# A change to a kernel

A Trainium2 kernel in raw Bass. Each change is traced through the code before it is run; then its result is given, and at the end why.

## The inputs

From the reference program:

~~~python
D_MODEL = 1024
BATCH = 1
SEQ = 256
DEPTH = 2
GRID_W = 64
CTX_LEN = 256
N_MIXERS = 2
N_ATTN_LAYERS = (DEPTH + 1) // 2
N_HGRN_LAYERS = DEPTH // 2
EPS = 1e-6
HEAD_DIM = 64
N_HEADS = D_MODEL // HEAD_DIM
N_KV_HEADS = 4
GROUP = N_HEADS // N_KV_HEADS
WINDOW = 128
BLOCK = 128
ROPE_THETA = 10000.0
ATTN_IN_W = (N_HEADS + 2 * N_KV_HEADS) * HEAD_DIM
HG_EXPAND = 128
HG_HEADS = D_MODEL // HG_EXPAND
HG_DK = HG_EXPAND
HG_DV = D_MODEL // HG_HEADS
HG_DF = HG_HEADS * HG_DK
HG_CHUNK = 32
HG_SPLITS = [HG_DF, 2 * HG_DF, 3 * HG_DF, 3 * HG_DF + D_MODEL]
HG_IN_W = 3 * HG_DF + 2 * D_MODEL
D_FF = 2816
CONV_W = 3
DEPTH_2 = 1
DIL_GROUPS = ((128, 1), (512, 4), (2048, 16))
DIL_HEADS = 4
DIL_WIDTH = len(DIL_GROUPS) * DIL_HEADS * HEAD_DIM
DIL_OUT = DIL_HEADS * HEAD_DIM
SWA_Q_HEADS = 16
SWA_KV_HEADS = 2
SWA_REP = SWA_Q_HEADS // SWA_KV_HEADS
SWA_WINDOW = 128
SWA_Q_WIDTH = SWA_Q_HEADS * HEAD_DIM
SWA_KV_WIDTH = SWA_KV_HEADS * HEAD_DIM
ATTN_BLOCK = 128
TOP_K = 4
def setup_inputs(seed=0):
    out = dict(first_inputs(seed))
    for name, value in second_inputs(seed + 1).items():
        if name != "x":
            out[name + "_2"] = value
    return out
def setup_inputs(seed=0):
    import zlib
    import numpy as np
    out = dict(_drawn_inputs(seed))
    spreads = {}
    factors = {'attn_q_gain': 8.0,
     'attn_k_gain': 6.031,
     'attn_sink': 8.0,
     'ffn_conv_b': 3.255,
     'sinks_2': 4.396,
     'b_gate_2': 8.0,
     'b_up_2': 8.0,
     'b_down_2': 6.51,
     'ln2_b_2': 2.842,
     'hgrn_o_gain': 2.685,
     'hgrn_lb_logits': 2.745,
     'router_b_2': 3.153}
    for name, (base, spread) in spreads.items():
        noise = np.random.default_rng([zlib.crc32(name.encode()), seed]).standard_normal(out[name].shape)
        drawn = base * np.exp(spread * noise) if base else spread * noise
        out[name] = __import__('jax').numpy.asarray(drawn.astype(out[name].dtype))
    for name, factor in factors.items():
        out[name] = (out[name] * factor).astype(out[name].dtype)
    return out
~~~

## The kernel

This version passes the check below. Parts that the changes do not touch are left out, as marked.

~~~python
from contextlib import ExitStack
import numpy as np
import concourse.bass as bass
from concourse import mybir
ALU = mybir.AluOpType
ACT = mybir.ActivationFunctionType
AX = mybir.AxisListType.X
F32 = mybir.dt.float32
F32R = mybir.dt.float32r
I32 = mybir.dt.int32
U8 = mybir.dt.uint8
P = 128
D = 1024
KC = D // P
SEQ, CTX = 256, 256
TOK = SEQ + CTX
NT, XT = TOK // P, SEQ // P
HD = 64
# ... lines 19 to 24 left out
E = 32
SLOTS = 64
UNIT = 4096
RING = 3
PASSES = -(-SEQ // SLOTS)
ITEMS = E * (PASSES - 1)
ALPHA = 2.0 ** 0.25
BANKS = 8
CONST = {}
def _lay():
    at = 0
# ... lines 36 to 53 left out
def constants():
    c = np.zeros((P, NCONST), np.float32)
    def put(name, v):
        at, n = CONST[name]
# ... lines 58 to 70 left out
    far = np.float32(1e33)
# ... lines 72 to 89 left out
def program(nc, a, out):
    with ExitStack() as ctx:
        def sb(name, shape, dt=F32):
            return ctx.enter_context(nc.sbuf_tensor(name, shape, dt))
        def sem(name):
            return ctx.enter_context(nc.semaphore(name))
        PS = [ctx.enter_context(nc.psum_tensor(f"bank{i}", [P, 512], F32)) for i in range(BANKS)]
        ring_at = -(-nc.sbuf_base // 32) * 32
        ring = sb("ring", [P, RING, UNIT])
        arena_at = -(-nc.sbuf_base // 32) * 32
        arena = sb("arena", [P, 80 * 256])
        xr_at = -(-nc.sbuf_base // 32) * 32
        xr = sb("xr", [P, NT, D])
        hT_at = -(-nc.sbuf_base // 32) * 32
        hT = sb("hT", [P, KC, TOK])
# ... lines 105 to 107 left out
        modp = sb("modp", [P, 2, 512])
# ... lines 109 to 134 left out
        ident = C("ident")
        def region(at, *shape):
            n = int(np.prod(shape))
            assert at + n <= 80 * 256, (at, n)
            v = arena[:, at:at + n]
            if len(shape) == 1:
                return v
            names = "abcd"[:len(shape)]
            return v.rearrange(f"p ({' '.join(names)}) -> p {' '.join(names)}",
                               **{k: s for k, s in zip(names, shape)})
# ... lines 145 to 223 left out
        rv = region(2048, NT, D)
        rg = region(6144, XT, D)
# ... lines 226 to 230 left out
        ro = region(18432, XT, D)
# ... lines 232 to 238 left out
        gb2 = region(9472, 8, SEQ)
        wide_p = nc.alloc_sbuf_tensor_at("wide_p", [P, 2, 6 * SEQ], F32, offset=modp_at)
        P2 = [wide_p[:, 0, :], wide_p[:, 1, :], region(11520, 6 * SEQ)]
# ... lines 242 to 255 stand in the diff
        sg = region(M0 + 2048, 512)
# ... lines 257 to 289 stand in the diff
        group, reader, nth = {}, [], []
        seen = {"act": 0, "dve": 0}
        def add(key, who):
            assert key not in group, key
            group[key] = len(reader)
# ... lines 295 to 297 left out
        units, unit_no = [], {}
        def stream(key, *pieces):
            unit_no[key] = len(units)
# ... lines 301 to 303 left out
        def ring_col(s, lo, n):
            return ring[:, s, :].rearrange("p (k n) -> p k n", k=KC)[:, :, lo:lo + n]
        def ring_row(s, n):
            return ring[:, s, 0:n * D].rearrange("p (k n) -> p k n", k=n)
# ... lines 308 to 331 left out
        ALL, XS = range(NT), range(XT)
# ... lines 333 to 393 left out
        rks = {(0, 0): hT[:, 0:4, :], (1, 0): hT[:, 4:8, :], (0, 1): rk,
               (1, 1): heads4(gb[:, 2:4, :].rearrange("p a b -> p (a b)"))}
        rfs = {(0, 0): heads4(xr[:, XT:NT, :].rearrange("p a b -> p (a b)")), (1, 0): last_sums,
               (0, 1): heads4(ring[:, RING - 1, 0:4 * TOK]), (1, 1): heads4(ring[:, RING - 1, 4 * TOK:8 * TOK])}
        SCANS = [(0, 0), (1, 0), (0, 1), (1, 1)]
# ... lines 399 to 591 left out
        slot_of, before_load, landed = [], [], []
# ... lines 593 to 611 left out
        unit_landed = [sem(f"unit_landed{i}") for i in range(RING)]
        units_used = sem("units_used")
        psum_ready = sem("psum_ready")
# ... lines 615 to 662 left out
        gate_landed, up_landed, down_landed = ([[sem(f"moe_{kind}_landed_{parity}_{half}") for half in ("first", "second")]
# ... lines 664 to 669 left out
        ht_ready, hhT_ready, gd_ready, yg_ready, sums_closed = (
            sem("hiddent_closed"), sem("hhT_ready"), sem("down_closed"), sem("yg_ready"), sem("token_sums_closed"))
        y_runs_ready, gates_ready, gate_closed_t, gateT_ready, bd_landed = (
            sem("y_runs_ready"), sem("gates_ready"), sem("gates_turned"), sem("gateT_ready"),
            sem("down_bias_landed"))
        gates_read, far_taken = sem("gates_read"), sem("far_sums_taken")
        gate_half_used, up_half_used, down_half_used = (
            sem("gate_half_used"), sem("up_half_used"), sem("down_half_used"))
# ... lines 678 to 682 left out
        def helpers(eng, own, name):
            count, got, last = {}, {}, [-1]
            def do(ins, s=own, n=1):
                count[s.name] = count.get(s.name, 0) + n
                ins.then_inc(s, n)
                eng.wait_ge(s, count[s.name])
            def signal(s):
                count[s.name] = count.get(s.name, 0) + 1
                eng.sem_inc(s, 1)
# ... lines 692 to 694 left out
            def take(key):
                g = group[key]
                assert reader[g] == name and g > last[0], key
                last[0] = g
                eng.wait_ge(psum_ready, g + 1)
                return PS[g % BANKS]
            def pe_past(key):
                eng.wait_ge(psum_ready, group[key] + 1)
            return do, signal, await_next, take, pe_past
        block = ctx.enter_context(nc.Block())
        def expert_half(sp, name, e, turn, j, landed):
            w = a[name][0][bass.ds(e, 1)]
            if name == "w_down_2":
                src = w.rearrange("e (j p c) n -> p (e j) (c n)", j=2, p=P)[:, j, :]
# ... lines 709 to 752 stand in the diff
            expert_weights(sp, "w_gate_2", e, 0, gate_landed[q])
            expert_weights(sp, "w_up_2", e, 0, up_landed[q])
            expert_weights(sp, "w_down_2", e, 0, down_landed[q])
        def far_item(eng, j):
            return eng.value_load(fari[0:1, bass.ds(j, 1)], min_val=0, max_val=E - 1)
        def far_count(eng):
            return eng.value_load(npairs[0:1, 0:1], min_val=0, max_val=ITEMS // 2)
        def further(eng, n, body):
            with eng.If(n > 0):
                with eng.Fori(0, n) as p:
                    body(p)
        def moe_sync(sp):
# ... lines 765 to 773 stand in the diff
                    far_expert(sp, far_item(sp, 2 * p + q), 2 * p + q + E, q)
            further(sp, far_count(sp), far_units)
            for n, t in enumerate(reversed(XS)):
                for h in range(2):
                    sp.wait_ge(out_ready, 2 * n + h + 1)
                    sp.dma_start(out[0, t * P:(t + 1) * P, h * 512:(h + 1) * 512], xr[:, t, h * 512:(h + 1) * 512])\
                        .then_inc(stored, 16)
            sp.wait_ge(stored, 64)
        def low_part(eng, l, fc, g, then):
            s = slot_of[unit_no[("up", l, fc // 2)]]
# ... lines 784 to 787 left out
        def _(pool):
            steps = [0]
            def do(ins, s=None):
                if s is None:
                    s = pool_step
                    steps[0] += 1
                    ins.then_inc(s, 1)
                    pool.wait_ge(s, steps[0])
                else:
                    ins.then_inc(s, 1)
# ... lines 798 to 807 left out
            def grow_keys(b):
                for n in range(MASKED):
                    h = LEVELS[n]
                    for d in range(2):
                        pool.wait_ge(psum_ready, group["lev", b, n, d] + 1)
# ... lines 813 to 824 left out
            pool.wait_ge(psum_ready, group[unit_end[HG_UNITS[-1]]] + 1)
# ... lines 826 to 830 left out
            for t in XS:
                pool.wait_ge(y_ready, 2 * t + 2)
                pool.tensor_copy(y_runs[:, t, :, :], xr[:, t, :].rearrange("p (q c) -> p c q", c=8))\
                    .then_inc(y_runs_ready, 1)
        @block.sync
        def _(sp):
            def tokens():
                sp.dma_start(xr[:, 0:XT, :], a["x"][0].rearrange("(t p) d -> p t d", p=P)).then_inc(x_landed, 16)
            def context():
                sp.dma_start(xr[:, XT:NT, :], a["ctx"][0].rearrange("(t p) d -> p t d", p=P)).then_inc(ctx_landed, 16)
            def constants():
                lo, hi = CONST["ident"][0], CONST["selb"][0]
                sp.dma_start(const[:, lo:hi], a["const"][:, lo:hi]).then_inc(params_landed, 16)
                sp.dma_start(rows[:, :], a["rows"].partition_broadcast(P)).then_inc(params_landed, 16)
            def score_masks():
                for lo, hi in ((0, CONST["ident"][0]), (CONST["selb"][0], NCONST)):
# ... lines 847 to 849 left out
            def gate_biases():
                for g in range(2):
                    sec = a["ada_b"][0][(2 + 3 * g) * D:(3 + 3 * g) * D]
                    for row in (2 * g, 2 * g + 1):
                        sp.dma_start(gb[:, row, :], sec.partition_broadcast(P)).then_inc(rows_landed, 16)
            early = {1: (constants,), 3: (context,), 6: (score_masks, level_masks), 7: (gate_biases,)}
            sp.dma_start(cols[:, :], a["cols"]).then_inc(cols_landed, 16)
            tokens()
# ... lines 858 to 863 stand in the diff
                        sp.wait_ge(w_low, before_load[n][1])
                if n == unit_no[("w2", 4)]:
                    sp.wait_ge(psum_ready, group[("first2", 1, 1)] + 1)
                    for i, name in enumerate(("ln1_g_2", "ln1_b_2", "ln2_g_2", "ln2_b_2")):
                        sp.dma_start(gb[:, i, :], a[name][0].partition_broadcast(P)).then_inc(ln_landed, 16)
                if n == unit_no[("wo2", 1)]:
                    sp.wait_ge(psum_ready, group[("pa", 3)] + 1)
                    sp.dma_start(down_bias, a["b_down_2"][0]).then_inc(bd_landed, 16)
# ... lines 872 to 874 left out
                for dst, src in pieces:
                    sp.dma_start(dst(slot_of[n]), src).then_inc(unit_landed[slot_of[n]], 16)
                if n == unit_no[("ada", 1, 4)]:
                    sp.wait_ge(gates_read, 1)
                    for g, row in ((0, 0), (1, 1)):
                        sec = a["ada_b"][1][(2 + 3 * g) * D:(3 + 3 * g) * D]
# ... lines 881 to 883 left out
        def _(pe):
# ... lines 885 to 894 left out
            def close(ins, key):
                assert group[key] == closed[0], (key, group[key], closed[0])
                closed[0] += 1
                ins.then_inc(psum_ready, 1)
# ... lines 899 to 908 left out
            def mm(o, l, r, start, stop):
                return pe.matmul(o, l, r, start=start, stop=stop)
# ... lines 911 to 950 left out
            def pair(tag, v):
                for t in range(2 * v, 2 * v + 2):
                    await_next(xn_ready)
                    for q in range(4):
                        key = ("pair", tag, v, q)
                        ps = bank(key) if t % 2 == 0 else PS[group[key] % BANKS]
                        for c in range(2):
                            k = 2 * q + c
                            m = mm(ps[:, c * SEQ + t % 2 * P:c * SEQ + t % 2 * P + P], xr[:, t, k * P:(k + 1) * P],
                                   diag[:, t, :], True, True)
                        if t % 2:
                            close(m, key)
# ... lines 963 to 992 left out
            def ffn(l, T):
# ... lines 994 to 1017 left out
                def down(u, t, h, chunks=None):
# ... lines 1019 to 1280 left out
            for b in range(2):
# ... lines 1282 to 1303 left out
                pe.wait_ge(freed["dve"], nth[group["lev", b, MASKED - 1, 1]])
                pe.wait_ge(freed["act"], nth[group["lev", b, NL, 1]])
# ... lines 1306 to 1481 left out
            def keep_clock(ps, n, at=0):
                for _ in range(n):
                    mm(ps[:, at:at + 384], ident, C("ident", 0, 384), True, True)
            def turn_y(t):
                for h in range(2):
                    await_next(y_ready)
                    ps = bank(("turn", "y2", t, h))
                    for i in range(4):
                        m = pe.transpose(ps[:, i * P:(i + 1) * P], xr[:, t, (4 * h + i) * P:(4 * h + i + 1) * P], ident)
                    close(m, ("turn", "y2", t, h))
            def logits(t, ps):
# ... lines 1493 to 1499 stand in the diff
                    mixed_out(b, t)
            turn_y(0)
# ... lines 1502 to 1506 left out
            ps = bank(("rank",))
            keep_clock(ps, 2, at=128)
            await_next(route_ready)
            mm(ps[:, 0:E], C("before"), chosen[:, 0, :], True, True)
            mm(ps[:, E:2 * E], C("ones"), chosen[:, 0, :], True, False)
            mm(ps[:, E:2 * E], C("before"), chosen[:, 1, :], False, True)
            mm(ps[:, 2 * E:3 * E], C("ones"), chosen[:, 0, :], True, False)
            close(mm(ps[:, 2 * E:3 * E], C("ones"), chosen[:, 1, :], False, True), ("rank",))
            pe.wait_ge(freed["dve"], nth[-1])
            BG, BU = PS[0], PS[1]
            BX, BS = PS[2:4], PS[2]
            BH, BD = BG, BU
            SUM = [[PS[4 + 2 * t + h] for h in range(2)] for t in XS]
            def gather():
                for k in range(KC):
                    for t in XS:
                        m = mm(BX[k // 4][:, k % 4 * P:(k % 4 + 1) * P], y_runs[:, t, k, :], sel[:, t, :],
# ... lines 1524 to 1526 left out
            def turn_sel():
                for q in range(2):
                    for t in XS:
                        m = pe.transpose(BS[:, (2 * q + t) * P:(2 * q + t + 1) * P], selg[:, q, t, :], ident)
                m.then_inc(gt_ready, 1)
            def combine(q, closed=None):
                for t in reversed(XS):
                    for h in range(2):
                        m = mm(SUM[t][h][:, :], selgT[64 * h:64 * h + 64, q, t, :], yg[64 * h:64 * h + 64, :],
# ... lines 1536 to 1545 stand in the diff
                        pe.wait_ge(xg_ready, 2 * p + 1 + k // 4)
# ... lines 1547 to 1553 stand in the diff
                return m
            def bias_times(q, out, row, opens):
                for f in range(2):
                    m = mm(out[64 * f:64 * f + 64, :], bias_row[row:row + E, q, :],
                           bias[row:row + E, f * 512:(f + 1) * 512], opens, not opens)
                return m
            def gate_and_up(p, q, i, turn):
                weights_times(p, q, BG, halves(turn, GATE_AT), gate_landed, gate_half_used, True)
                pe.wait_ge(bias_row_ready, 2 * (p + 1))
                pe.wait_ge(yg_ready, i + 1)
                bias_times(q, BG, 0, False).then_inc(gg_ready, 1)
                bias_times(q, BU, E, True)
                weights_times(p, q, BU, halves(turn, UP_AT), up_landed, up_half_used, False).then_inc(gu_ready, 1)
            def turn_hidden(i):
                pe.wait_ge(hh_ready, i + 1)
                for c in range(4):
                    m = pe.transpose(BH[:, c * P:(c + 1) * P], hh[:, c * P:(c + 1) * P], ident)
                m.then_inc(ht_ready, 1)
            def down(p, q, turn):
                i = 2 * p + q
                places = halves(turn, DOWN_AT)
                pe.wait_ge(hhT_ready, i + 1)
                for k in range(KC):
                    if k % 4 == 0:
# ... lines 1578 to 1584 stand in the diff
                m.then_inc(gd_ready, 1)
            def biases():
                pe.wait_ge(gateT_ready, 1)
# ... lines 1588 to 1594 stand in the diff
                gate_and_up(p, 0, i, 2 * turn)
                if first:
                    biases()
                else:
                    combine(1)
                pe.wait_ge(selg_ready, 4 * (p + 1))
                turn_sel()
                turn_hidden(i)
                down(p, 0, 2 * turn)
                if last:
                    add_tokens()
                gate_and_up(p, 1, i + 1, 2 * turn + 1)
                pe.wait_ge(selgT_ready, p + 1)
                if not last:
                    pe.wait_ge(sel_ready, 4 * (p + 2))
                    gather()
                combine(0)
                turn_hidden(i + 1)
                down(p, 1, 2 * turn + 1)
            keep_clock(SUM[1][1], 2)
            pe.wait_ge(sel_ready, 4)
            pe.wait_ge(y_runs_ready, 2)
# ... lines 1617 to 1630 stand in the diff
            pair(E // 2 - 1, E // 2 - 1, last=True)
            pe.wait_ge(yg_ready, E + 1)
            combine(1, sums_closed)
            def far_pair(p):
# ... lines 1635 to 1637 left out
                for q in range(2):
                    i = 2 * p + q + E
                    gate_and_up(n, q, i, 0)
# ... lines 1641 to 1647 stand in the diff
                        turn_sel()
                    turn_hidden(i)
                    down(n, q, 0)
                    pe.wait_ge(yg_ready, i + 2)
# ... lines 1652 to 1654 left out
        def _(act):
            do, signal, await_next, take, pe_past = helpers(act, act_step, "act")
            F = freed["act"]
            def ada(l, blk):
                ps = take(("adap", l, blk))
                do(act.activation(modp[:, ada_turn[l, blk], :], ps[:, :], ACT.Copy), F)
                signal(modp_ready)
            def std(n, width, eps="eps6"):
                await_next(ss_ready)
                do(act.activation(stat[:, n:n + width], stat[:, n:n + width], ACT.Sqrt, bias=C(eps)[:, 0:1],
                                  scale=1.0 / {1: D, 4: HD, 64: HD, 8: P}[width]), std_ready)
# ... lines 1666 to 1671 left out
            def split_pair(tag, v, l, i, high, high_sem, low_sem):
                tok = slice(v * SEQ, (v + 1) * SEQ)
                for q in range(4):
                    n = lows[low_sem.name] = lows.get(low_sem.name, -1) + 1
                    if q % 2 == 0:
# ... lines 1677 to 1679 left out
                        for c in range(2):
                            k, cut = 2 * q + c, slice(c * SEQ, (c + 1) * SEQ)
                            do(act.activation(modp[:, 0, cut], ps[:, cut], ACT.Identity,
                                              bias=modT[:, l, 24 * i + k, v:v + 1], scale=coef[:, l, i, k, v:v + 1]),
# ... lines 1684 to 1686 left out
                    do(act.activation(high[:, 2 * q:2 * q + 2, tok],
                                      modp[:, q % 2, :].rearrange("p (k c) -> p k c", k=2), ACT.Copy), high_sem)
# ... lines 1689 to 1717 left out
            def ffn(l, T):
# ... lines 1719 to 1747 left out
                for u in range(1, (FC + 3) // 4):
                    m = min(4, FC - 4 * u)
                    if u >= 2:
                        act.wait_ge(units_used, unit_done[unit_no[("down", l, u - 2)]][1])
# ... lines 1752 to 1787 left out
            for t in ALL:
# ... lines 1789 to 1791 left out
                for k in range(4):
                    do(act.activation(hT[:, k, tok], ps[:, k * P:(k + 1) * P], ACT.Identity,
                                      bias=modT[:, 0, k, v:v + 1], scale=coef[:, 0, 0, k, v:v + 1]),
# ... lines 1795 to 1913 left out
            def take_half(j):
# ... lines 1915 to 1921 left out
                elif z:
                    for t in (ALL if key[0] == "hv" else XS):
# ... lines 1924 to 1927 left out
                        else:
                            do(act.activation(rg[cut], ps[:, :], ACT.Silu), F)
                            signal(rg_ready)
            def forget(d, b, z):
                for i in (2 * z, 2 * z + 1):
                    h = 4 * b + i
                    do(act.activation(rfs[d, b][:, i, :], rks[d, b][:, i, :], ACT.Identity,
                                      bias=stat[:, 160 + h:161 + h], scale=stat[:, 168 + h:169 + h]), forget_ready)
# ... lines 1936 to 1941 left out
            square_sum(3)
            half_high(1)
# ... lines 1944 to 1955 stand in the diff
                signal(kd_turned)
            def take_state(b, d):
# ... lines 1958 to 1961 left out
            def take_level(b, n, d):
# ... lines 1963 to 1967 left out
                act.wait_ge(freed["dve"], nth[group["lev", b, MASKED - 1, 1]])
# ... lines 1969 to 2096 left out
            for i in range(STEPS2):
                if 0 < i <= len(U2):
                    u = U2[i - 1]
                    n, st, pr = keys2(u), stats2(i - 1), P2[(i - 1) % 3]
                    heads, w = (4, n) if u[0] == "b" else (2, 3 * n)
# ... lines 2102 to 2148 left out
            def ln_root(t):
                st = stat[:, 8 * t:8 * t + 4]
                await_next(ln_spread)
                do(act.activation(st[:, 3:4], st[:, 1:2], ACT.Sqrt, bias=C("eps5")[:, 0:1]), std_ready)
            def root_table():
                do(act.activation(tst[:, 8:9], C("eps5"), ACT.Sqrt))
# ... lines 2155 to 2161 stand in the diff
            for t in XS:
                ln_root(t)
                take_y(t)
            await_next(route_max)
            for t in XS:
                do(act.activation(gate[:, t, :], lgx[:, t, 0:E], ACT.Exp, bias=tst[:, t:t + 1]),
                   gate_exp if t else act_step)
            def take_gather(n):
                for j in range(2):
                    act.wait_ge(gx_ready, 2 * n + j + 1)
                    act.activation(xg[:, 4 * j:4 * j + 4, :], PS[2 + j][:, :].rearrange("p (k s) -> p k s", k=4),
                                   ACT.Copy).then_inc(xg_ready, 1)
            def take_sel():
                act.activation(selgT[:, :, :, :], PS[2][:, :].rearrange("p (q t c) -> p q t c", q=2, t=2), ACT.Copy)\
# ... lines 2176 to 2179 left out
            def take_item(i):
                act.wait_ge(ht_ready, i + 1)
                act.activation(hhT[:, :, :], PS[0][:, :].rearrange("p (c s) -> p c s", c=4), ACT.Copy)\
                    .then_inc(hhT_ready, 1)
                act.wait_ge(gd_ready, i + 1)
                act.activation(yg[:, :], PS[1][:, :], ACT.Copy).then_inc(yg_ready, 1)
            def pair(p, last=False):
                i = 2 * p
                gate_sigmoid(i)
                act.wait_ge(gt_ready, p + 1)
                take_sel()
                take_item(i)
                gate_sigmoid(i + 1)
                if not last:
                    take_gather(p + 1)
# ... lines 2195 to 2201 stand in the diff
            far_pairs = far_count(act)
            pair(E // 2 - 1, last=True)
            def far_pair(p):
# ... lines 2205 to 2217 left out
        def _(dve):
            do, signal, await_next, take, pe_past = helpers(dve, dve_step, "dve")
# ... lines 2220 to 2421 left out
            def turned(ps, n, w, t, o, tmp):
                heads = n // HD
                halves = lambda v: v.rearrange("p (h z c) -> p h z c", z=2, c=16)
# ... lines 2425 to 2554 left out
            def hg_low(j):
                key, z = HALVES[j]
                s = slot_of[unit_no[key]]
# ... lines 2558 to 2561 left out
            for t in ALL:
# ... lines 2563 to 2566 left out
                for h in range(2):
                    gated_add(("down", 0, t, h), h, t, GATE[(0, 1)])
                signal(res_ready)
            split_pair("h1", 0, 1, 0, hx_high, hx_low, hx_high_ready, hx_low_ready)
            inverse_norm(2)
            inverse_norm(3)
# ... lines 2573 to 2586 stand in the diff
                    do(dve.tensor_tensor_scan(v, v, C("ones", 0, 1).broadcast_to((P, SEQ)), 1.0, ALU.mult, ALU.mult))
                lo = SEQ + d
                o = k[:, heads, lo:lo + SEQ - 1]
# ... lines 2590 to 2597 stand in the diff
                v = rg[:, t, :].rearrange("p (h c) -> p h c", h=HG)
                do(TT(v, v, ROW("og").unsqueeze(1).broadcast_to((P, HG, P)), ALU.mult))
            def grow_queries(b, n, d):
# ... lines 2601 to 2605 left out
                if MASKED <= n < NL:
                    late, early = late_early(decay(d, b, n), 1, d)
                    seen = late_early(rks[d, b][:, :, 0:SEQ], h, d)[1]
                    do(TT(seen, seen, late.broadcast_to((P, 4, SEQ // (2 * h), h)), ALU.mult), coarse_k_grown)
            def keep_diagonal(b):
                for t in XS:
                    ps = take(("diag", b, t))[:, :].rearrange("p (i c) -> p i c", i=4)
                    do(TT(rA[:, t, :, :], ps, ident.unsqueeze(1).broadcast_to((P, 4, P)), ALU.mult), F)
# ... lines 2614 to 2807 left out
            def mix(t, h, ps):
                cut = (slice(None), t, slice(h * 512, (h + 1) * 512))
                do(STT(out=acc[cut], in0=xr[cut], scalar=ALPHA, in1=ps[:, :], op0=ALU.mult, op1=ALU.add), F)
# ... lines 2811 to 2814 left out
            def ln_apply(t, g, halves, after):
                st = stat[:, 8 * t:8 * t + 4]
                for h in range(2):
                    cut = slice(h * 512, (h + 1) * 512)
                    o = xr[:, t, cut]
                    do(STT(out=o, in0=halves[h], scalar=st[:, 0:1], in1=gb[:, g, cut], op0=ALU.subtract, op1=ALU.mult))
                    if h == 0:
# ... lines 2822 to 2829 stand in the diff
            dve.wait_ge(ln_landed, 64)
            for b in range(2):
                for t in XS:
                    mix(t, b, take(("wo2", b, t)))
# ... lines 2834 to 2838 left out
            do(TT(lgx[:, :, 0:E], ps[:, 0:2 * E].rearrange("p (t e) -> p t e", t=2),
                  ROW("rb").unsqueeze(1).broadcast_to((P, 2, E)), ALU.add), F)
            for t in XS:
                do(dve.max(out=top[:, t, :], in_=lgx[:, t, :]))
            do(dve.tensor_scalar(tst[:, 0:2], top[:, :, 0], -1.0, None, ALU.mult), route_max)
            do(dve.memset(top[:, :, 4:8], -3e38))
            for t in XS:
# ... lines 2846 to 2851 stand in the diff
            do(dve.reciprocal(tst[:, 2:4], tst[:, 2:4]))
            do(TT(gate[:, :, :], gate[:, :, :], tst[:, 2:4].unsqueeze(2).broadcast_to((P, 2, E)), ALU.mult), gates_ready)
            for j, v in enumerate((chosen, gate)):
                do(dve.tensor_copy(table[:, 0:E, 2 * j + 2:2 * j + 4], v[:, 0:2, :].rearrange("p t e -> p e t")))
            ps = take(("rank",))
            do(dve.tensor_copy(table[:, 0:E, 0:2], ps[:, 0:2 * E].rearrange("p (t e) -> p e t", t=2)))
            do(dve.tensor_copy(rank[:, :, :], ps[:, 0:3 * E].rearrange("p (t e) -> p t e", t=3)), F)
# ... lines 2859 to 2881 left out
            def hidden(i, link):
                dve.wait_ge(gg_ready, i + 1)
                dve.tensor_scalar(hm[:, :], PS[0][:, :], 7.0, None, ALU.min).then_inc(hm_ready, 1)
# ... lines 2885 to 2891 left out
            def pair(p, last=False):
                i = 2 * p
                link, n = chain(LINK0 + p * LINKS)
                hidden(i, link)
                if not last:
                    dve.wait_ge(gx_ready, 2 * (p + 1))
                    link(dve.tensor_copy(cur[:, :, :], table[:, bass.ds(i + 2, 2), :]))
                    select_tokens()
                hidden(i + 1, link)
                if not last:
                    select_biases()
                    dve.wait_ge(gt_ready, p + 1)
                    select_gates()
                assert n[0] == LINKS - last
# ... lines 2906 to 2999 left out
~~~

## The check

Each version is built for the chip and then run in the instruction-level simulator with its race detector on. The run must end, and the outputs must be finite and agree with the reference within bounds. A version can fail by a data race, a semaphore race, a deadlock, NaN or inf, wrong values, a read of memory that it has not written, or a refusal by the build. The simulator fills memory that was never written with NaN and refuses most reads of bytes that still belong to an earlier tile. The race detector takes semaphore waits and drains, with what follows from them, as order. Queue order serves between TensorE's matmuls and transposes, except in the row-tile case below; on another engine it does not order a compute instruction's write after an earlier compute instruction's read, whatever the distance. It also counts as data races, when nothing orders them, two engines on one PSUM bank and 32-partition quadrant, reads included; two matmuls from different row tiles of one tiling mode into one bank and quadrant; and two Pool instructions in which different Q7 cores both read or both write the same 16 partitions, the cores being counted from each operand's start partition. A wait on an engine's compute instruction covers its earlier compute instructions. Most reads of SBUF or PSUM bytes last written under another tensor's name are refused, padding included.

## Change 1, to the kernel above

~~~diff
--- before.py
+++ after.py
@@ -242,14 +242,24 @@
         PT2 = region(13056, 2, 512)
         freed_w = nc.alloc_sbuf_tensor_at("freed_w", [P, 2, UNIT], F32, offset=xr_at + 4 * XT * D)
         assert hT_at == xr_at + 4 * NT * D and gb_at == hT_at + 4 * KC * TOK and UNIT * 2 == XT * D + KC * TOK + 2 * D
+        hT_place = nc.alloc_sbuf_tensor_at("hT_place", [P, UNIT], F32, offset=hT_at)
+        sides = freed_w[:, :, :].rearrange("p a (z n) -> p (a z) n", z=2)[:, 0:4:3, :]
         ninth = nc.alloc_sbuf_tensor_at("ninth", [P, UNIT], F32, offset=spare_at)
         assert spare_at + 4 * UNIT <= const_at + 4 * CONST["ident"][0]
-        half_place = [ring[:, 0, :], ninth[:, :], ring[:, 2, :], region(0, UNIT), ring[:, 1, :], region(UNIT, UNIT),
-                      region(2 * UNIT, UNIT), freed_w[:, 0, :], freed_w[:, 1, :]]
+        LAST = 80 * 256 - UNIT // 2
+        tenth = nc.alloc_sbuf_tensor_at("tenth", [P, UNIT], F32, offset=arena_at + 4 * LAST)
+        assert arena_at + 4 * (LAST + UNIT) == xr_at + 4 * XT * D
+        half_place = [hT_place[:, :], ring[:, 0, :], ninth[:, :], region(LAST - UNIT, UNIT), ring[:, 2, :],
+                      region(0, UNIT), ring[:, 1, :], region(UNIT, UNIT), sides, tenth[:, :]]
+        PLACES = len(half_place)
         GATE_AT, UP_AT, DOWN_AT = 0, 2, 4
         def halves(e, at):
-            return [half_place[(6 * e + at + j) % 9] for j in range(2)]
-        M0 = (6 - RING) * UNIT
+            return [half_place[(6 * e + at + j) % PLACES] for j in range(2)]
+        def chunk(place, c):
+            if len(place.shape) == 3:
+                return place[:, c // 2, c % 2 * D:c % 2 * D + D]
+            return place[:, c * D:(c + 1) * D]
+        M0 = 2 * UNIT
         xg = region(M0, KC, 2 * SLOTS)
         hm = region(M0 + 1024, 512)
         um = region(M0 + 1536, 512)
@@ -257,33 +267,35 @@
         hh = region(M0 + 2560, 512)
         hhT = region(M0 + 3072, 4, P)
         yg = region(M0 + 3584, 512)
-        bias = region(M0 + 4096, D)
         lists = last_e[:, :, :].rearrange("p a b -> p (a b)")
-        rw = region(M0 + 5120, KC, E)
-        sel = region(M0 + 5376, XT, 2 * SLOTS)
-        selg = region(M0 + 5632, 2, XT, P)
-        selgT = region(M0 + 6144, 2, XT, P)
+        sel = region(M0 + 4096, XT, 2 * SLOTS)
+        selg = region(M0 + 4352, 2, XT, P)
+        selgT = region(M0 + 4864, 2, XT, P)
         table = lists[:, 0:(E + 2) * 7].rearrange("p (e c) -> p e c", c=7)
         cur = lists[:, 256:270].rearrange("p (q c) -> p q c", q=2)
         bias_row = lists[:, 512:512 + 2 * SLOTS].rearrange("p (q c) -> p q c", q=2)
-        lgx = region(M0 + 6872, 2, 40)
-        top = region(M0 + 6952, 2, 8)
-        pick = region(M0 + 6968, 2, 40)
-        gate = region(M0 + 7048, 2, E)
-        chosen = region(M0 + 7112, 2, E)
-        rank = region(M0 + 7176, 3, E)
-        extra = region(M0 + 7272, 2, E)
-        far = region(M0 + 7336, 3, ITEMS + 2)
-        fari = region(M0 + 7630, ITEMS + 2).bitcast(I32)
-        npairs = region(M0 + 7728, 1).bitcast(I32)
-        tst = region(M0 + 7730, 16)
-        gateT = region(M0 + 7746, 256)
-        down_bias = modp[0:E, :, :].rearrange("p a b -> p (a b)")
-        alpha = rw[:, :, :].rearrange("p k e -> p (k e)")[:, 0:P]
+        far = region(M0 + 5376, 3, ITEMS + 2)
+        fari = region(M0 + 5670, ITEMS + 2).bitcast(I32)
+        npairs = region(M0 + 5768, 1).bitcast(I32)
+        assert M0 + 5770 + 6 * E <= LAST - UNIT
+        chosen = region(M0 + 3072, 2, E)
+        rank = region(M0 + 3136, 3, E)
+        gate_wide = region(M0 + 5770, 2, 3 * E)
+        gate = gate_wide[:, :, 2 * E:3 * E]
+        lgx = region(M0 + 3328, 2, 40)
+        top = region(M0 + 3408, 2, 8)
+        pick = region(M0 + 3424, 2, 40)
+        extra = region(M0 + 3504, 2, E)
+        tst = region(M0 + 3568, 16)
+        gateT = region(M0 + 3584, 256)[2 * E:3 * E, :]
+        rw = region(M0 + 3840, KC, E)
+        yT = region(LAST, KC, SEQ)
+        bias = modp[:, :, :].rearrange("p a b -> p (a b)")
+        down_bias = bias[2 * E:3 * E, :]
+        alpha = region(M0 + 5964, P)
         y_runs = xn[:, :, :].rearrange("p t (c q) -> p t c q", c=8)
         WIDE = (ITEMS + 2) // 2
         wide = region(M0 + 1024, WIDE * E).rearrange("p (j e) -> p j e", e=E)
-        junk = region(M0 + 2048, D)
         acc = xr[:, XT:NT, :]
         assert xn_at == modp_at + 4 * 1024
         NL = len(LEVELS)
@@ -709,44 +721,47 @@
             else:
                 src = w.rearrange("e (p j c) n -> p (e j) (c n)", j=2, p=P)[:, j, :]
             at = {"w_gate_2": GATE_AT, "w_up_2": UP_AT, "w_down_2": DOWN_AT}[name]
-            sp.dma_start(halves(turn, at)[j], src).then_inc(landed[j], 16)
+            place = halves(turn, at)[j]
+            if len(place.shape) == 3:
+                src = src.rearrange("p (z n) -> p z n", z=2)
+            sp.dma_start(place, src).then_inc(landed[j], 16)
         def expert_weights(sp, name, e, turn, landed):
             for j in range(2):
                 expert_half(sp, name, e, turn, j, landed)
         def first_experts(sp):
+            expert_half(sp, "w_up_2", 0, 0, 1, up_landed[0])
             sp.wait_ge(SEM[owner[0][0]], owner[0][1])
-            expert_weights(sp, "w_gate_2", 0, 0, gate_landed[0])
+            expert_half(sp, "w_gate_2", 0, 0, 1, gate_landed[0])
+            expert_half(sp, "w_up_2", 0, 0, 0, up_landed[0])
             for row, name in ((0, "b_gate_2"), (E, "b_up_2")):
                 sp.dma_start(bias[row:row + E, :], a[name][0]).then_inc(bias_landed, 16)
             sp.wait_ge(SEM[owner[2][0]], owner[2][1])
             sp.wait_ge(psum_ready, group[("wo2", 0, 1)] + 1)
-            expert_weights(sp, "w_up_2", 0, 0, up_landed[0])
+            expert_weights(sp, "w_down_2", 0, 0, down_landed[0])
             sp.wait_ge(SEM[owner[1][0]], owner[1][1])
             sp.wait_ge(psum_ready, group[("wo2", 1, 1)] + 1)
-            expert_weights(sp, "w_down_2", 0, 0, down_landed[0])
-            expert_half(sp, "w_gate_2", 1, 1, 0, gate_landed[1])
+            expert_weights(sp, "w_gate_2", 1, 1, gate_landed[1])
             sp.wait_ge(psum_ready, group[("route",)] + 1)
-            expert_half(sp, "w_gate_2", 1, 1, 1, gate_landed[1])
             expert_half(sp, "w_up_2", 1, 1, 0, up_landed[1])
+            sp.wait_ge(y_runs_ready, 2)
+            expert_half(sp, "w_up_2", 1, 1, 1, up_landed[1])
             sp.wait_ge(gate_half_used, 1)
-            expert_half(sp, "w_up_2", 1, 1, 1, up_landed[1])
+            expert_half(sp, "w_down_2", 1, 1, 0, down_landed[1])
             sp.wait_ge(gg_ready, 1)
-            expert_half(sp, "w_down_2", 1, 1, 0, down_landed[1])
-            sp.wait_ge(up_half_used, 1)
             expert_half(sp, "w_down_2", 1, 1, 1, down_landed[1])
         def next_expert(sp, e, turn):
             gate, up, down = gate_landed[turn % 2], up_landed[turn % 2], down_landed[turn % 2]
+            sp.wait_ge(up_half_used, e - 1)
+            expert_half(sp, "w_gate_2", e, turn, 0, gate)
             sp.wait_ge(gu_ready, e - 1)
-            expert_half(sp, "w_gate_2", e, turn, 0, gate)
+            expert_half(sp, "w_gate_2", e, turn, 1, gate)
             sp.wait_ge(down_half_used, e - 1)
-            expert_half(sp, "w_gate_2", e, turn, 1, gate)
+            expert_half(sp, "w_up_2", e, turn, 0, up)
             sp.wait_ge(gd_ready, e - 1)
-            expert_half(sp, "w_up_2", e, turn, 0, up)
+            expert_half(sp, "w_up_2", e, turn, 1, up)
             sp.wait_ge(gate_half_used, e)
-            expert_half(sp, "w_up_2", e, turn, 1, up)
+            expert_half(sp, "w_down_2", e, turn, 0, down)
             sp.wait_ge(gg_ready, e)
-            expert_half(sp, "w_down_2", e, turn, 0, down)
-            sp.wait_ge(up_half_used, e)
             expert_half(sp, "w_down_2", e, turn, 1, down)
         def far_expert(sp, e, i, q):
             sp.wait_ge(gd_ready, i)
@@ -765,9 +780,9 @@
             sp.wait_ge(psum_ready, group[("pb", 3)] + 1)
             sp.dma_start(rw[:, :, :], a["router_w_2"][0].rearrange("(k p) n -> p k n", p=P)).then_inc(rw_landed, 16)
             first_experts(sp)
-            with sp.Fori(0, (E - 2) // 6) as v:
-                for z in range(6):
-                    next_expert(sp, 6 * v + 2 + z, 2 + z)
+            with sp.Fori(0, (E - 2) // PLACES) as v:
+                for z in range(PLACES):
+                    next_expert(sp, PLACES * v + 2 + z, 2 + z)
             sp.wait_ge(rank_ready, 1)
             def far_units(p):
                 for q in range(2):
@@ -858,6 +873,9 @@
             for n, pieces in enumerate(units):
                 for load in early.get(n, ()):
                     load()
+                if n == unit_no[("wo2", 1)]:
+                    sp.wait_ge(psum_ready, group[("g", 15)] + 1)
+                    expert_half(sp, "w_gate_2", 0, 0, 0, gate_landed[0])
                 if before_load[n]:
                     sp.wait_ge(SEM[before_load[n][0]], before_load[n][1])
                     if before_load[n][0] == "w_low":
@@ -1493,7 +1511,7 @@
                 for k in range(KC):
                     if k % 4 == 0:
                         await_next(hT_ready)
-                    m = mm(ps[:, t * E:(t + 1) * E], hT[:, k, t * P:(t + 1) * P], rw[:, k, :], k == 0, k == KC - 1)
+                    m = mm(ps[:, t * E:(t + 1) * E], yT[:, k, t * P:(t + 1) * P], rw[:, k, :], k == 0, k == KC - 1)
                 return m
             for b in range(2):
                 for t in XS:
@@ -1536,10 +1554,15 @@
                                False, closed is not None)
                         if closed is not None:
                             m.then_inc(closed, 1)
-            def add_tokens(opens=False):
+            def add_tokens(again=False):
                 for t in XS:
                     for h in range(2):
-                        mm(SUM[t][h][:, :], alpha, xr[:, t, h * 512:(h + 1) * 512], opens, False)
+                        o = SUM[t][h][:, :]
+                        if again:
+                            mm(o, alpha, xr[:, t, h * 512:(h + 1) * 512], True, False)
+                        else:
+                            mm(o.rearrange("p (q c) -> p c q", c=8), alpha, y_runs[:, t, :, 64 * h:64 * h + 64], False,
+                               False)
             def weights_times(p, q, out, places, landed_sem, half_used, opens):
                 for k in range(KC):
                     if k % 4 == 0:
@@ -1547,7 +1570,7 @@
                         pe.wait_ge(landed_sem[q][k // 4], 16 * (p + 1))
                     for f in range(2):
                         m = mm(out[64 * f:64 * f + 64, :], xg[:, k, q * SLOTS:(q + 1) * SLOTS],
-                               places[k // 4][:, (k % 4) * D + f * 512:(k % 4) * D + f * 512 + 512],
+                               chunk(places[k // 4], k % 4)[:, f * 512:f * 512 + 512],
                                opens and k == 0, not opens and k == KC - 1)
                     if k == 3:
                         m.then_inc(half_used, 1)
@@ -1578,7 +1601,7 @@
                         pe.wait_ge(down_landed[q][k // 4], 16 * (p + 1))
                     for h in range(2):
                         m = mm(BD[64 * h:64 * h + 64, :], hhT[:, k % 4, 64 * (k // 4):64 * (k // 4) + 64],
-                               places[k // 4][:, (k % 4) * D + h * 512:(k % 4) * D + h * 512 + 512],
+                               chunk(places[k // 4], k % 4)[:, h * 512:h * 512 + 512],
                                k == 0, k == KC - 1)
                     if k == 3:
                         m.then_inc(down_half_used, 1)
@@ -1588,7 +1611,7 @@
                 pe.wait_ge(bd_landed, 16)
                 for t in XS:
                     for h in range(2):
-                        mm(SUM[t][h][:, :], gateT[0:E, t * P:(t + 1) * P], down_bias[:, h * 512:(h + 1) * 512], True,
+                        mm(SUM[t][h][:, :], gateT[:, t * P:(t + 1) * P], down_bias[:, h * 512:(h + 1) * 512], True,
                            False)
             def pair(p, turn, first=False, last=False):
                 i = 2 * p
@@ -1617,14 +1640,14 @@
             gather()
             pe.wait_ge(gates_ready, 1)
             for t in XS:
-                m = pe.transpose(SUM[0][0][0:E, t * P:(t + 1) * P], gate[:, t, :], ident)
+                m = pe.transpose(SUM[0][0][0:3 * E, t * P:(t + 1) * P], gate_wide[:, t, :], ident)
             m.then_inc(gate_closed_t, 1)
             pe.wait_ge(bias_landed, 32)
             pair(0, 0, first=True)
-            with pe.Fori(0, (E // 2 - 2) // 3) as v:
-                for z in range(3):
-                    pair(3 * v + 1 + z, 1 + z)
-            for p in range(E // 2 - 1 - (E // 2 - 2) % 3, E // 2 - 1):
+            with pe.Fori(0, (E // 2 - 2) // 5) as v:
+                for z in range(5):
+                    pair(5 * v + 1 + z, 1 + z)
+            for p in range(E // 2 - 1 - (E // 2 - 2) % 5, E // 2 - 1):
                 pair(p, p)
             pe.wait_ge(rank_ready, 1)
             far_pairs = far_count(pe)
@@ -1641,7 +1664,7 @@
                     if q:
                         pe.wait_ge(selgT_ready, n + 1)
                         pe.wait_ge(far_taken, p + 1)
-                        add_tokens(opens=True)
+                        add_tokens(again=True)
                         combine(0)
                     else:
                         pe.wait_ge(selg_ready, 4 * (n + 1))
@@ -1944,12 +1967,12 @@
             for j in range(len(HALVES)):
                 if 1 < j < len(HALVES) - 1:
                     half_high(j + 1)
+                if 9 <= j < 17:
+                    forget(*SCANS[(j - 9) // 2], (j - 1) % 2)
                 take_half(j)
                 if j == 0:
                     half_high(2)
                     split_pair("h1", 1, 1, 0, hx_high, hx_high_ready, hx_low_ready)
-                if 8 <= j < 16:
-                    forget(*SCANS[(j - 8) // 2], j % 2)
             def take_keys(b, d, z):
                 ps = take(("kt", b, d, z))
                 do(act.activation(rD[d][:, z, :, :], ps[:, :].rearrange("p (t c) -> p t c", t=4), ACT.Copy), F)
@@ -2155,7 +2178,7 @@
             def take_y(t):
                 for h in range(2):
                     ps = take(("turn", "y2", t, h))
-                    do(act.activation(hT[:, 4 * h:4 * h + 4, t * P:(t + 1) * P],
+                    do(act.activation(yT[:, 4 * h:4 * h + 4, t * P:(t + 1) * P],
                                       ps[:, :].rearrange("p (k q) -> p k q", k=4), ACT.Copy), F)
                     signal(hT_ready)
             root_table()
@@ -2195,7 +2218,7 @@
                 take_item(i + 1)
             take_gather(0)
             act.wait_ge(gate_closed_t, 1)
-            act.activation(gateT[0:E, :], PS[4][0:E, 0:256], ACT.Copy).then_inc(gateT_ready, 1)
+            act.activation(gateT, PS[4][2 * E:3 * E, 0:256], ACT.Copy).then_inc(gateT_ready, 1)
             with act.Fori(0, E // 2 - 1) as p:
                 pair(p)
             act.wait_ge(rank_ready, 1)
@@ -2573,14 +2596,16 @@
             hg_low(1)
             hg_low(2)
             split_pair("h1", 1, 1, 0, hx_high, hx_low, hx_high_ready, hx_low_ready)
-            def keys_and_context(d, b, z):
-                k, f = rks[d, b], rfs[d, b]
-                heads = slice(2 * z, 2 * z + 2)
+            def keys(d, b, z):
+                k = rks[d, b]
                 for i in (2 * z, 2 * z + 1):
                     h = 4 * b + i
                     await_next(forget_ready)
                     do(dve.tensor_scalar(k[:, i, :], k[:, i, :], minus_oml[:, h:h + 1], oml[:, h:h + 1], ALU.mult,
                                          ALU.add))
+            def context_decay(d, b, z):
+                k, f = rks[d, b], rfs[d, b]
+                heads = slice(2 * z, 2 * z + 2)
                 for i in (2 * z, 2 * z + 1):
                     v = f[:, i, SEQ:TOK]
                     v = v if d else v[:, ::-1]
@@ -2590,8 +2615,10 @@
                 do(TT(o, o, f[:, heads, lo + 1 - 2 * d:lo + SEQ - 2 * d], ALU.mult), kdec_ready)
             for j in range(3, len(HALVES)):
                 hg_low(j)
+                if 11 <= j < 19:
+                    context_decay(*SCANS[(j - 11) // 2], (j - 1) % 2)
                 if 10 <= j < 18:
-                    keys_and_context(*SCANS[(j - 10) // 2], j % 2)
+                    keys(*SCANS[(j - 10) // 2], j % 2)
             for t in XS:
                 await_next(rg_ready, 2)
             for t in XS:
@@ -2822,8 +2849,8 @@
                         await_next(std_ready)
                         do(dve.reciprocal(st[:, 3:4], st[:, 3:4]))
                     do(STT(out=o, in0=o, scalar=st[:, 3:4], in1=gb[:, g + 1, cut], op0=ALU.mult, op1=ALU.add), after)
+            signal(yg_ready)
             do(dve.memset(lgx[:, :, :], -3e38))
-            do(dve.memset(yg[:, :], 0.0), yg_ready)
             do(dve.memset(table[:, :, :], 0.0))
             for row in (0, E):
                 do(dve.tensor_copy(table[row:row + E, 0:E, 6], C("ident")[row:row + E, row:row + E]))
@@ -2846,6 +2873,7 @@
                 do(dve.match_replace(out=pick[:, t, :], in_to_replace=top[:, t, :], in_values=lgx[:, t, :],
                                      imm_value=3e38))
             do(dve.tensor_scalar(chosen[:, :, :], pick[:, :, 0:E], 3e38, None, ALU.is_equal), route_ready)
+            do(dve.memset(gate_wide[:, :, 0:2 * E], 0.0))
             await_next(gate_exp)
             do(TT(gate[:, :, :], gate[:, :, :], chosen[:, :, :], ALU.mult))
             do(dve.tensor_reduce(tst[:, 2:4], gate[:, :, :], AX, ALU.add))
~~~

### Trace

1. Hunks in order. (a) `half_place` goes from 9 to 10 places: `hT_place`, ring 0, `ninth`, arena 14336..18432, ring 2, arena 0..4096, ring 1, arena 4096..8192, `sides`, `tenth`. `M0` drops from 12288 to 8192. (b) MoE scratch is repacked; `bias` and `down_bias` share `modp`; `yT` replaces `hT` for y; `gate_wide` is new. (c) `expert_half` and the SP loop change, and `first_experts` and `next_expert` get new waits. (d) An early load goes into `hT_place` after `("g", 15)`. (e) PE: `yT` in logits, `add_tokens` from `y_runs`, `chunk`, `gateT` at partitions 64..96, unroll 5. (f) ACT `forget` moves one trip later. (g) DVE `keys` and `context_decay` are split. (h) The `yg` memset becomes `signal(yg_ready)`, and `gate_wide` gets a memset.

2. Space. LAST = 20480 − 2048 = 18432, so index 3 is 14336..18432. `M0 + 5770 + 192` = 14154, under 14336. `alpha` takes 14156..14284, also under. `tenth` takes 18432..22528, which is the arena tail plus the first 2048 floats of `xr`, as its assert requires. `yT` takes 8·256 = 2048 at 18432 and ends at 20480. All of it fits.

3. `sides`: `freed_w` is 8192 floats, namely xr's context half, hT (4096) and gb rows 0 and 1. Quarters 0 and 3 are xr[:, 2:4] and gb rows 0 and 1, while quarters 1 and 2 are exactly `hT_place`. The two do not overlap. `chunk` picks `c // 2`, matching the DMA's `"p (z n) -> p z n"`.

4. Reuse distances in `next_expert`. The half numbered 6e+k takes the place of 6e+k−10. Gate 0 replaces up 0 of e−2, and `wait_ge(up_half_used, e - 1)` is that count. Gate 1 replaces up 1 (`gu_ready, e - 1`), up 0 replaces down 0 (`down_half_used, e - 1`), up 1 replaces down 1 (`gd_ready, e - 1`), down 0 replaces gate 0 of e−1 (`gate_half_used, e`), and down 1 replaces gate 1 (`gg_ready, e`). At e=2 the values are 1,1,1,1,2,2; at e=17 they are 16 and 17; at e=31 they are 30 and 31. All agree.

5. Loop counts. SP: 30 // 10 = 3 trips, e = 10v+2+z, covering 2..31; the turn has e's parity and 6·10 ≡ 0 mod 10. PE: 14 // 5 = 2 trips, pairs 1..10, then range(11, 15), then 15. Since 12p mod 10 repeats every 5, turn 1+z names the same places as p. Each landed semaphore sees its next DMA only after PE passed the earlier wait, so the 16·(p+1) values stay unambiguous.

6. Can `first_experts` stall? Expert 0's six halves are issued before any wait on PE's expert work. Expert 1's gate and up follow `route` and `y_runs_ready`. Only expert 1's down waits for `gate_half_used` 1 and `gg_ready` 1, which need expert 0 alone. No cycle.

7. Is `sides` free at `route`? `acc` and gb rows 0 and 1 are last read in `ln_apply`, whose `after` raises `y_ready`; `turn_y` follows, then logits, then route. Ordered. The second norm's rows 2 and 3 lie outside.

8. Is `tenth` free? xr tokens are read by PE `turn_y` and by Pool's `y_runs` copy; `yT` is read by logits. The load follows `group[("route",)] + 1` and `sp.wait_ge(y_runs_ready, 2)`. Closed. A later read of xr under its old name would be refused, so `add_tokens` matters: the main path now reads `y_runs`. With `again` it reads xr, but `opens=True` there would already have discarded the main sums unless xr held them, and it follows `far_taken`. The DVE write itself is left out; the prior code is consistent only if it exists.

9. Does the `add_tokens` permutation hold? y_runs[t, c, q] = xr[t, 8q+c]. Half h takes q = 64h + q', so the column is 512h + 8q' + c, and the output view `"p (q c) -> p c q"` places it at 8q'+c. Correct; 512 columns, one bank, accumulating after `biases` opened the sum.

10. `gateT`: the transpose output is [96, 128] per t from `gate_wide[:, t, :]`; columns 0..63 are zeroed by the new memset before `gates_ready`. ACT copies partitions 64..96 to 64..96. `down_bias` is on 64..96, so the operands share a row group at a legal start. `combine` uses 64-row tiles, a different tiling mode from these 32-row ones; `biases` alone uses row 64 in the SUM banks. No row-tile clash shows.

11. `bias` in `modp`, on top of P2[0]: does a probability tile still live? The passing load of `down_bias` there needs `("pa", 3)`, and the new loads follow `("pb", 3)`. `rw` at 12032..12288 lies in P2[2], whose last use likely comes before pa 3 and pb 3. The order of `U2` is left out, but this fits the `pa` wait.

12. `yg` without its memset: who writes before the first read? Pair 0 runs `biases` in place of `combine(1)`; `combine(0)` comes after `gate_and_up(0, 1, 1, …)` waits for `yg_ready` 2, item 0's ACT write. That write follows `gd_ready` 1, after PE's `biases` read `gateT` in the same columns and after logits read `rw`. ACT's increments follow PE's wait for 1, so the DVE increment is ordered first.

13. Short-lived buffers in hhT's columns (11264..11776): `chosen`, `rank`, `lgx`, `top`, `pick`, `extra`, `tst`. ACT's first `hhT` write needs `ht_ready` 1, hence `hh_ready` 1, hence DVE's `hidden(0)`. The far lists must be built before that; those lines are left out. `far`, `fari`, `npairs` and `gate` were kept outside.

14. HGRN shift. `forget` at j=9 is scan 0, z 0, after `take_half(8)`; at j=16 it is scan 3, z 1. `keys` at DVE j=10 needs that forget, which ACT runs at trip 9 right after `half_high(10)`; nothing there waits for DVE trip 11. `context_decay` at j=11 handles index 0, after keys index 0 at j=10; the last is j=18. That needs 19 halves: 5120 / 512 = 10 units, two halves each, gives 20. Semaphore counts are unchanged.

15. Earliest loads: `hT_place` after `("g", 15)` and 14336..18432 after `("pb", 3)`. The old code loaded `bias` and `rw` at 16384..17664 after the same `("pb", 3)`. The other tenants of 14336..16384 and hT's last reader stand in unseen lines.

16. Weighing: no printed line fails. The riskiest new access is the `tenth` load over xr and `yT`, closed by the `route` wait and `sp.wait_ge(y_runs_ready, 2)`. What remains is the unseen tenancy of step 15 and the far-list timing of step 13. The forecast is a pass.

Verdict before the run: it passes the check (chance of passing: 73 in 100).

### Result

The version passed the check.

## Why change 1 passed

A near version failed with a data race:

~~~text
RaceCondition: Single-core race (core 0)
WRITE(arena) without proper synchronization with prior op READ(arena) which is PE instruction #10356, but this WRITE is only synchronized with PE instructions through #10352.
Prior Instruction I-12276 :  PE Matmult out=[dt.float32@bank7_set:[[512, 128], [1, 8], [8, 64]]] in=[dt.float32@xn_set+1088:[[2048, 128], [128, 8], [1, 64]], dt.float32@arena_set+12032:[[20480, 128], [1, 128]]] start_tensor_calc=False stop_tensor_calc=False tile_size=(128, 128) tile_position=(0, 0) 
[cut]
~~~

From that version to this one:

~~~diff
--- before.py
+++ after.py
@@ -293,5 +293,5 @@
         bias = modp[:, :, :].rearrange("p a b -> p (a b)")
         down_bias = bias[2 * E:3 * E, :]
-        alpha = rw[:, :, :].rearrange("p k e -> p (k e)")[:, 0:P]
+        alpha = region(M0 + 5964, P)
         y_runs = xn[:, :, :].rearrange("p t (c q) -> p t c q", c=8)
         WIDE = (ITEMS + 2) // 2
~~~

The tightest place is `alpha`. `rw` moved to `region(M0 + 3840, KC, E)`, arena floats 12032 to 12288, inside `yg = region(M0 + 3584, 512)`, 11776 to 12288. `rw` can share those bytes because `logits` reads it before the experts begin. `alpha` is read much later: in the last pair `add_tokens()` follows `down(p, 0, 2 * turn)`.

The near version kept `alpha` inside `rw`. Its message shows the reader: a matmul into bank 7 with an `arena_set+12032` operand and `xn_set+1088`, which is the `add_tokens` matmul for t = 1, h = 1. The unordered writer is not printed. It is likely ACT's `act.activation(yg[:, :], PS[1][:, :], ACT.Copy)`, which waits only for `gd_ready`. That increment sits on `down`'s last matmul, likely #10352; the four `add_tokens` matmuls then end at #10356.

`alpha = region(M0 + 5964, P)` gives floats 14156 to 14284, past `gate_wide` (ending at 14154) and below the weight place at 14336. In the kernel before the change the alias was clear of `yg`: `rw` began at `M0 + 5120`, and `yg` ended at `M0 + 4096`.

The deciding rule is the message's: a wait covers PE only up to the signalling instruction, not the matmuls after it.

On a chip. No chip run of this version is shown, and a pass in the simulator leaves that open.

The trace in hindsight. The forecast was right, but no step named the real risk. Step 2 checked that `alpha` fits; step 12 saw `rw` lying in `yg`'s columns, yet neither asked how long `alpha` must live.

Step 10 is false in "`biases` alone uses row 64 in the SUM banks": `combine` reads `selgT[64 * h:64 * h + 64, q, t, :]`, which starts at row 64 for h = 1. The run shows no row-tile race. Step 6 is false in "Expert 1's gate and up follow `route` and `y_runs_ready`": `expert_weights(sp, "w_gate_2", 1, 1, gate_landed[1])` is issued before the `route` wait, up 0 follows `route`, and only up 1 follows `y_runs_ready`. Its conclusion of no cycle is not affected.

Steps 7, 8, 11, 13, 14 and 15 rested on left-out lines or guesses: the `ln_apply` calls, the far path's writes, the order of `U2`, the far lists, the length of `HALVES`, the older tenants. The pass settles these doubts for the simulator only.

To carry over. When scratch is repacked so that a buffer with a short life shares bytes with one rewritten in a loop, check every alias built on the short one, and compare its last read with the instruction whose semaphore releases the overwrite.
